# A change to a kernel

A Trainium2 kernel in Tile for eight cores. Each change is traced through the code before it is run; then its result is given, and at the end why.

## The inputs

From the reference program:

~~~python
D_MODEL = 1024
BATCH = 1
SEQ = 256
DEPTH = 2
CHUNK = 64
EPS = 1e-6
N_BRANCHES = 2
D_CONV = D_MODEL
CONV_KERNEL = 31
D_POOL = D_MODEL
POOL_WINDOWS = (2, 4, 8, 16)
N_POOL_GROUPS = len(POOL_WINDOWS)
POOL_GROUP = D_POOL // N_POOL_GROUPS
D_IN = 2 * D_CONV + D_POOL + N_BRANCHES * D_MODEL
N_MOD = 6
PEER_HEADS = 8
PEER_NKEYS = 128
PEER_EXPERTS = PEER_NKEYS * PEER_NKEYS
PEER_DKEY = 256
PEER_DHALF = PEER_DKEY // 2
PEER_TOPK = 16
PEER_BLOCK = 128
kernel_name = "hybrid_gated_conv_pool_peer_encoder"
_drawn_inputs = setup_float32
def setup_float32(seed: int = 0) -> dict:
    key = jax.random.key(0)
    ks = jax.random.split(key, 24)
    f32 = jnp.float32
    L, D = DEPTH, D_MODEL
    nrm = lambda k, shape, s: jax.random.normal(k, shape, f32) * s
    return {
        "x": nrm(ks[0], (BATCH, SEQ, D), 1.0),
        "c": nrm(ks[1], (BATCH, D), 1.0),
        "ada_w": nrm(ks[2], (L, D, N_MOD * D), 0.5 * D ** -0.5),
        "ada_b": nrm(ks[3], (L, N_MOD * D), 0.02),
        "norm1_g": 1.0 + nrm(ks[4], (L, D), 0.05),
        "w_in": nrm(ks[5], (L, D, D_IN), D ** -0.5),
        "b_in": nrm(ks[6], (L, D_IN), 0.02),
        "conv_w": nrm(ks[7], (L, CONV_KERNEL, D_CONV), CONV_KERNEL ** -0.5),
        "conv_b": nrm(ks[8], (L, D_CONV), 0.02),
        "conv_ln_g": 1.0 + nrm(ks[9], (L, D_CONV), 0.05),
        "conv_ln_b": nrm(ks[10], (L, D_CONV), 0.02),
        "w_conv_out": nrm(ks[11], (L, D_CONV, D), D_CONV ** -0.5),
        "pool_w": nrm(ks[12], (L, N_POOL_GROUPS, POOL_GROUP, POOL_GROUP), POOL_GROUP ** -0.5),
        "pool_scale": 0.5 + nrm(ks[13], (L, D_POOL), 0.1),
        "w_out": nrm(ks[14], (L, D, D), D ** -0.5),
        "b_out": nrm(ks[15], (L, D), 0.02),
        "norm2_g": 1.0 + nrm(ks[16], (L, D), 0.05),
        "peer_wq": nrm(ks[17], (L, D, PEER_HEADS * PEER_DKEY), D ** -0.5),
        "peer_keys": nrm(ks[18], (L, PEER_HEADS, 2, PEER_NKEYS, PEER_DHALF), PEER_DHALF ** -0.5),
        "peer_u": nrm(ks[19], (L, PEER_EXPERTS, D), D ** -0.5),
        "peer_v": nrm(ks[20], (L, PEER_EXPERTS, D), 1.0),
        "final_g": 1.0 + nrm(ks[21], (D,), 0.05),
    }
def setup_float32(seed=0):
    import zlib
    import numpy as np
    out = dict(_drawn_inputs(seed))
    spreads = {}
    factors = {'b_in': 3.423, 'conv_b': 2.781, 'conv_ln_b': 3.377}
    for name, (base, spread) in spreads.items():
        noise = np.random.default_rng([zlib.crc32(name.encode()), seed]).standard_normal(out[name].shape)
        drawn = base * np.exp(spread * noise) if base else spread * noise
        out[name] = __import__('jax').numpy.asarray(drawn.astype(out[name].dtype))
    for name, factor in factors.items():
        out[name] = (out[name] * factor).astype(out[name].dtype)
    return out
def setup_inputs():
    return {k: jnp.asarray(v).astype(jnp.bfloat16) for k, v in setup_float32(0).items()}
~~~

## The kernel

This version passes the check below. Parts that the changes do not touch are left out, as marked.

~~~python
import numpy as np
import ml_dtypes
from concourse import mybir
import concourse.bass as bass
BF = mybir.dt.bfloat16
F32 = mybir.dt.float32
H16 = mybir.dt.float16
I32 = mybir.dt.int32
A = mybir.AluOpType
F = mybir.ActivationFunctionType
X = mybir.AxisListType.X
RG = [list(range(8))]
# ... lines 13 to 43 left out
def kernel(tc, ins, outs):
    nc = tc.nc
    ins = {k: v[tuple(slice(None) for _ in v.shape)] for k, v in ins.items()}
# ... lines 47 to 49 left out
    oh_d = nc.inline_tensor(np.eye(8, dtype=np.float32), name="onehots")
# ... lines 51 to 69 left out
    with ExitStack() as es:
        cp = es.enter_context(tc.sbuf_pool(name="const", bufs=1))
        wp = es.enter_context(tc.sbuf_pool(name="w", bufs=1))
# ... lines 73 to 75 left out
        def ps(tag, shape, dt=F32, bufs=2):
            return pp.tile(shape, dt, name=tag, tag=tag, bufs=bufs)
# ... lines 78 to 81 left out
        def after(name):
            later(lambda: gate_by.append(marks[name]), name)
# ... lines 84 to 103 left out
        def load_ada(l, hs=(0, 1, 2)):
            if "ada" not in W[l]:
                W[l]["ada"] = wp.tile([128, 6144], BF, name=f"ada{l}", tag="ada")
            for h in hs:
                q = slice(2048 * h, 2048 * h + 2048)
                ld(W[l]["ada"][:, q], ins["ada_w"][l][:, q], 512 * KB)
        def load_win(l, ns=(0, 1, 2, 3)):
            if "win" not in W[l]:
                W[l]["win"] = wp.tile([128, 4, 8, 128], BF, name=f"win{l}", tag="win")
# ... lines 113 to 119 left out
        def load_wpp(l):
            src = ins["w_in"][l].rearrange("(k p) (j q) -> p k j q", p=128, q=1024)
            t = wp.tile([128, 8, 256], BF, name=f"wpp{l}", tag="wn", bufs=2)
            ld(t[:], src[:, :, 2, bass.ds((pid // 2) * 256, 256)], 512 * KB)
            W[l]["wpp"] = t
            t = wp.tile([128, 2, 128], BF, name=f"plw{l}", tag="plw", bufs=1)
            ld(t[:], ins["pool_w"][l, 0].rearrange("(h p) q -> p h q", p=128), 64 * KB)
            W[l]["plw"] = t
        def load_sq(l, nm, key):
            t = wp.tile([128, 8, 128], BF, name=f"{nm}{l}", tag=nm, bufs=1)
# ... lines 130 to 133 left out
        def load_wq(l):
            t = wp.tile([128, 8, 256], BF, name=f"wq{l}", tag="wn", bufs=2)
            ld(t[:], ins["peer_wq"][l].rearrange("(k p) q -> p k q", p=128), 512 * KB)
            W[l]["wq"] = t
            t = wp.tile([128, 2, 128], BF, name=f"keys{l}", tag="keys", bufs=1)
            ld(t[:], ins["peer_keys"][l, 0].rearrange("s n k -> n s k"), 64 * KB)
            W[l]["keys"] = t
        def load_u(l, i):
            t = wp.tile([128, 1024], BF, name=f"un{l}_{i}", tag="un", bufs=6)
            ld(t[:], ins["peer_u"][l, i * 128 : (i + 1) * 128, :], 256 * KB)
            W[l].setdefault("un", []).append(t)
        def load_v(l, i):
            t = wp.tile([128, 1024], BF, name=f"v{l}_{i}", tag="v", bufs=16)
            ld(t[:], ins["peer_v"][l, i * 128 : (i + 1) * 128, :], 256 * KB)
            W[l].setdefault("v", []).append(t)
        spq = []
        def later(fn, *need):
            spq.append((fn, need))
# ... lines 152 to 168 left out
        def table(f):
            S.activation(dmy[:], dmy[:], f)
# ... lines 171 to 177 left out
        table(F.Sigmoid)
        xnat = []
        for b in range(2):
            t = wp.tile([128, 1024], BF, name=f"xnat{b}", tag="v", bufs=16)
            ld(t[:], ins["x"][0, b * 128 : (b + 1) * 128, :], 256 * KB)
            xnat.append(t)
        pid = nc.sync.partition_id()
        load_win(0, (0, 1))
        for l in range(2):
            rowload(
                "b", "b_in", ins["b_in"][l].rearrange("(j q) -> j q", q=1024)[:, bass.ds(pid * 128, 128)], 5, q=dma
            )
        load_wpp(0)
        load_win(0, (2, 3))
        lim[0] = 1024 * KB
        blob_t = cp.tile([128, blob.shape[1]], I32, name="blob")
        load_ada(0, (1, 2))
        oh = cp.tile([128, 8], F32, name="oh")
        xin = cp.tile([128, 2, 128], BF, name="xin")
        dma(xin[:], ins["x"][0].rearrange("(b p) d -> p b d", p=128)[:, :, bass.ds(pid * 128, 128)])
        dma(oh[:], oh_d[bass.ds(pid, 1), :].broadcast_to([128, 8]))
        load_wq(0)
        ld(blob_t[:], blob_d[:], 400 * KB)
        for i in range(4):
            load_u(0, i)
        lim[0] = 1024 * KB
        band = cp.tile([128, 2, 256], BF, name="band")
        ld(band[:], band_d[bass.ds(pid // 2, 1)].rearrange("o (h p) t -> p (o h) t", p=128), 128 * KB)
        load_sq(0, "wco", "w_conv_out")
        load_u(0, 4)
        load_u(0, 5)
        load_sq(0, "wo", "w_out")
        for i in range(6, 10):
            later(lambda i=i: load_u(0, i), f"u0_{i - 6}")
        later(lambda: load_ada(1), "mod0")
        later(lambda: load_win(1, (0, 1)), "z0")
        for i in (10, 11):
            later(lambda i=i: load_u(0, i), f"u0_{i - 6}")
        after("pl00")
        later(lambda: lim.__setitem__(0, 768 * KB))
        for i in range(12, 16):
            later(lambda i=i: load_u(0, i), f"u0_{i - 6}")
        for i in range(8):
# ... lines 221 to 229 stand in the diff
            for f in fns:
                later(f)
            for i in vs:
                later(lambda i=i: load_v(1, i), "v0_1")
            for i in us:
                later(lambda i=i: load_u(1, i), f"u0_{i + 10}" if i < 6 else f"u1_{i - 6}")
        later_l1("g01", (0, 1), ())
        later_l1("ob00", (2, 3), ())
# ... lines 238 to 250 stand in the diff
        iot = blob_t[:, 0:256]
        cmpt = blob_t[:, 256:512].bitcast(BF)
        iob = blob_t[:, 512:576].bitcast(BF)
        iota8 = cp.tile([128, 128, 8], BF, name="iota8")
        codes = blob_t[:, 576 : 576 + NCELL]
        def tile_i(shape, dt, name, tag=None, bufs=1):
            return ip.tile(shape, dt, name=name, tag=tag or name, bufs=bufs)
        class Chan:
            def __init__(self, l):
                R = self.R = {}
                p = "r_"
                if l == 0:
                    xa = tile_i([128, 2, 8, 128], H16, "xga")
                    self.xga = xa
                    R["sga0"] = tile_i([128, 8, 1], F32, "sga0")
                    R["sga1"] = tile_i([128, 8, 1], F32, "sga1")
                else:
                    xo = tile_i([128, 2, 8, 128], BF, "xo", "x0")
                    R["sgf0"] = tile_i([128, 8, 1], F32, "sgf0")
                    R["sgf1"] = tile_i([128, 8, 1], F32, "sgf1")
                if l == 0:
                    R["s4"] = tile_i([128, 8, 4], F32, f"s4g{l}", "s4g")
                    R["s4n"] = tile_i([128, 8, 2], F32, "s4n")
                    R["sgb"] = tile_i([128, 8, 2], F32, f"sgb{l}", "sgb")
                    for n in ("sv", "y", "xgb"):
                        R[n] = tile_i([128, 8, 256], H16, f"{n}g{l}", f"{n}g")
                else:
                    R["s41"] = tile_i([128, 8, 2], F32, f"s4g{l}", "s4g")
                    for b in range(2):
                        R[f"sgb{b}"] = tile_i([128, 8, 1], F32, f"sgb{l}{b}")
                    for n in ("sv", "y", "xgb"):
                        R[n] = tile_i([128, 2, 8, 128], H16, f"{n}g{l}", f"{n}g")
                for b in range(2):
                    R[f"pr{b}"] = tile_i([16, 3, 8, 16], F32, f"pr{l}{b}", f"pr{b}")
                    R[f"gr{b}"] = tile_i([128, 8, 256], H16, f"gr{l}{b}", f"gr{b}")
                    R[f"or{b}"] = tile_i([128, 8, 128], H16, f"or{l}{b}", f"or{b}")
                names = list(R)
                aps = {n: R[n][:] for n in names if l == 0 or n not in ("sv", "y", "xgb")}
                if l:
                    for n in ("sv", "y", "xgb"):
                        for b in range(2):
                            aps[f"{n}{b}"] = R[n][:, b]
# ... lines 293 to 296 left out
                if l == 0:
                    for n, r, w in (("mga", "gr1", 16), ("mgb", "gr0", 32), ("mgc", "sv", 48)):
# ... lines 299 to 327 left out
        S.activation(csg[:], cin[:], F.Sigmoid)
# ... lines 329 to 337 left out
        def diag(l, js, eng="v"):
            if "dg" not in W[l]:
                W[l]["dg"] = wp.tile([128, 31, 128], BF, name=f"dg{l}", tag="dg", bufs=1)
            for j in js:
# ... lines 342 to 344 left out
                else:
                    S.activation(o, idb[:], F.Copy, scale=c)
# ... lines 347 to 356 left out
        def rowbc2(rt, tag="sm"):
# ... lines 358 to 366 left out
        def evac(eng, out, in_):
            return S.activation(out, in_, F.Copy) if eng == "a" else V.tensor_copy(out, in_)
        def mod_send(l, a, b, name):
            ada = W[l]["ada"]
            mp = ps("sm", [128, 48])
            for i in range(a, b):
                T.matmul(mp[:, i - a : i - a + 1], ada[:, i * 128 : (i + 1) * 128], cact[:], start=True, stop=True)
# ... lines 374 to 411 left out
        def bias_z(l, ns=(0, 1, 2, 3)):
            d = W[l]
            bp = ps("sm", [128, 4])
            if "bz" not in d:
                d["bz"] = tile_i([128, 4], F32, f"bz{l}")
            w, o = ro["b_in"]
            for n in ns:
                for k in range(8):
                    T.matmul(bp[:, n : n + 1], d["win"][:, n, k, :], d["sh1"][:, k : k + 1], start=(k == 0), stop=(k == 7))
            for n in ns:
                c = o + 5 * l + (1, 0, 3, 4)[n]
                V.tensor_add(d["bz"][:, n : n + 1], bp[:, n : n + 1], colb[:, c : c + 1])
# ... lines 424 to 428 left out
        def pool_t(l, e0="a", e1="a"):
            d = W[l]
            d["wpt"] = wp.tile([128, 2, 1024], BF, name=f"wpt{l}", tag="wpt", bufs=1)
            for h, e in ((0, e0), (1, e1)):
                tr8(lambda k: d["wpp"][:, k, h * 128 : (h + 1) * 128], e, d["wpt"][:, h, :])
        def pool_w(l, engs="aa"):
            d = W[l]
            d["wpool"] = wp.tile([128, 8, 128], H16, name=f"wpoolh{l}", tag="wpool", bufs=1)
# ... lines 437 to 451 left out
        def keys_t(l, e0="a", e1="v"):
            d = W[l]
            d["wqt"] = wp.tile([128, 2, 1024], BF, name=f"wqt{l}", tag="wpt", bufs=1)
            for h, e in ((0, e0), (1, e1)):
                tr8(lambda k: d["wq"][:, k, h * 128 : (h + 1) * 128], e, d["wqt"][:, h, :])
            kp = ps("sm", [128, 256], BF)
            for h in range(2):
                T.transpose(kp[:, h * 128 : (h + 1) * 128], d["keys"][:, h, :], idb[:])
            d["kt"] = wp.tile([128, 2, 128], BF, name=f"kt{l}", tag="kt", bufs=1)
            evac(e1, d["kt"][:].rearrange("p h n -> p (h n)"), kp[:])
        def keys_w(l, qs):
            d = W[l]
            if "wka" not in d:
                d["wka"] = wp.tile([128, 8, 256], H16, name=f"wka{l}", tag="wka", bufs=1)
            for q in qs:
                mpp = ps("tr", [128, 2, 256])
                for kk in range(2):
                    k = 2 * q + kk
                    for h in range(2):
                        T.matmul(
                            mpp[:, kk, h * 128 : (h + 1) * 128],
                            d["wqt"][:, h, k * 128 : (k + 1) * 128],
                            d["kt"][:, h, :],
                            start=True,
                            stop=True,
                        )
                k = 2 * q
                if q % 2:
                    V.tensor_tensor(
                        d["wka"][:, k : k + 2, :],
                        mpp[:],
                        d["A2"][:, k : k + 2].unsqueeze(2).broadcast_to([128, 2, 256]),
                        A.mult,
                    )
                else:
                    for kk in range(2):
                        S.activation(d["wka"][:, k + kk, :], mpp[:, kk], F.Copy, scale=d["A2"][:, k + kk : k + kk + 1])
        def keys_b(l):
            d = W[l]
            qp = ps("sm", [128, 2])
# ... lines 492 to 502 left out
            bp = ps("sm", [128, 256])
# ... lines 504 to 512 left out
            S.activation(d["bs"][:], bp[:], F.Copy)
# ... lines 514 to 516 left out
        def U(n, engs="av"):
            for j in range(n):
                l, i = uq_.pop(0)
                t = wp.tile([128, 8, 128], BF, name=f"ut{l}_{i}", tag="ut", bufs=16)
                un = W[l]["un"][i]
                tr8(lambda k: un[:, k * 128 : (k + 1) * 128], engs[j % len(engs)], t[:].rearrange("p k e -> p (k e)"))
                W[l].setdefault("ut", []).append(t)
                done.add(f"u{l}_{i}")
                pump()
        xr = tile_i([128, 256], F32, "xr")
        def sumsq(bs, n, x=xr):
            sq = tile_i([128, 256], BF, f"sq{n}", "sq", 2)
            st = tile_i([128, 2], F32, f"st{n}", "st", 2)
            sp = ps("sm", [128, 2])
            lo, hi = bs[0] * 128, bs[-1] * 128 + 128
            S.activation(sq[:, lo:hi], x[:, lo:hi], F.Square)
# ... lines 533 to 536 left out
        FILL = {}
        def fill(key):
            for f in FILL.get(key, ()):
# ... lines 540 to 575 left out
        def row_rms(l, rt, lo, hi):
            d = front(l)
            rb_p = ps("sm", [128, 256])
            for b in range(lo // 128, hi // 128):
                rowbc(rb_p[:, b * 128 : (b + 1) * 128], rt[:, b : b + 1])
            S.activation(d["rb"][:, lo:hi], rb_p[:, lo:hi], F.Copy)
# ... lines 582 to 584 left out
        def zsig(l, n, lo, hi):
            d = W[l]
            S.activation(d["sg"][:, max(n - 1, 0), lo:hi], d["zz"][:, n, lo:hi], F.Sigmoid, bias=d["bz"][:, n : n + 1])
# ... lines 588 to 597 left out
        def conv_mm(l, lo, hi, js):
            d = W[l]
            if 0 in js:
                d[f"cv{lo}"] = ps("sm", [128, 256])
# ... lines 602 to 604 left out
        def conv_out(l, lo, hi):
# ... lines 606 to 608 left out
            S.activation(d["uq"][:, lo:hi], cv[:, lo:hi], F.Square, bias=col("cb", l))
        def mixer(l, rt, zv, zlo):
# ... lines 611 to 613 left out
            if l == 0:
                cb_p = ps("sm", [128, 128], BF)
                T.transpose(cb_p[:], rb_[:], idb[:])
                V.tensor_copy(colb[:], cb_p[:])
                bias_z(0, (0, 1))
                diag(0, range(9, 13))
            row_rms(l, rt, zlo, 256)
            for n in (2, 3):
                dst[n] = ps("mm", [128, 256])
# ... lines 623 to 632 left out
            sp = ps("sm", [128, 4])
# ... lines 634 to 639 left out
            if l == 0:
                bias_z(0, (2, 3))
# ... lines 642 to 649 left out
            mu = rowbc2(ms, "mm")
# ... lines 651 to 656 left out
            rsb = rowbc2(rs, "mm")
# ... lines 658 to 662 left out
            S.activation(nsg[:], nn[:], F.Sigmoid, bias=col("lb", l), scale=col("lg", l))
# ... lines 664 to 670 left out
            for b in range(2):
                zq = ps("mm", [128, 128])
# ... lines 673 to 676 left out
                S.activation(pt[:, b, :], zq[:], F.Copy, scale=rt[:, b : b + 1])
            fill((l, "sv2"))
            po = ps("mm", [128, 256])
# ... lines 680 to 684 left out
            cp_ = ps("mm", [128, 256])
            for k in range(8):
                T.matmul(cp_[:], d["wco"][:, k, :], svg[:, k, :], start=(k == 0), stop=(k == 7))
            warm(3, l)
            y = tile_i([128, 256], H16, f"y{l}", "nf")
            V.tensor_mul(y[:], cp_[:], sg[:, 1, :])
# ... lines 691 to 696 left out
            op = ps("mm", [128, 256])
# ... lines 698 to 707 left out
            table(F.Gelu)
# ... lines 709 to 726 left out
        def conv_mm_h(l, b, js):
            d = W[l]
            if 0 in js:
                d[f"cv{b}"] = ps("sm", [128, 128])
            for j in js:
                T.matmul(
                    d[f"cv{b}"][:], d["dg"][:, j, :], d["up"][:, b * 128 + j : b * 128 + 128 + j], start=(j == 0), stop=(j == 30)
                )
# ... lines 735 to 738 left out
        def stats(l, b, name):
            d, h = W[l], half(b)
            sp = ps("sm", [128, 2])
# ... lines 742 to 746 left out
        def z23(l, lo, hi):
            d = W[l]
            t = ps("mm", [128, 2, hi - lo])
            for n in (2, 3):
                for k in range(8):
                    T.matmul(t[:, n - 2, :], d["win"][:, n, k, :], d["hA"][:, k, lo:hi], start=(k == 0), stop=(k == 7))
            V.tensor_tensor(
                d["zz"][:, 2:4, lo:hi], t[:], d["rb"][:, lo:hi].unsqueeze(1).broadcast_to([128, 2, hi - lo]), A.mult
            )
            for n in (2, 3):
                zsig(l, n, lo, hi)
        def ln_a(l, b):
            d, h = W[l], half(b)
            ms = tile_i([128, 2], F32, f"ms{l}{b}")
            V.tensor_reduce(ms[:], d[f"s4g{b}"].rearrange("p r b -> p b r"), axis=X, op=A.add)
            mu = ps("mm", [128, 128])
            rowbc(mu[:], ms[:, 0:1])
            vr = tile_i([128, 1], F32, f"vr{l}{b}")
            V.tensor_mul(vr[:], ms[:, 0:1], ms[:, 0:1])
            V.tensor_sub(vr[:], ms[:, 1:2], vr[:])
            rs = tile_i([128, 1], F32, f"rs{l}{b}")
            rms(rs[:], vr[:])
            V.tensor_sub(d["cen"][:, h], d["uc"][:, h], mu[:])
            d[f"rs{b}"] = rs
        def ln_b(l, b):
            d, h = W[l], half(b)
            rsb = ps("mm", [128, 128])
            rowbc(rsb[:], d[f"rs{b}"][:])
            nn, nf, nsg, sv = (d[n][:, h] for n in ("nn", "nf", "nsg", "sv"))
            V.tensor_mul(nn, d["cen"][:, h], rsb[:])
            S.activation(nsg, nn, F.Sigmoid, bias=col("lb", l), scale=col("lg", l))
            V.tensor_scalar(nf, nn, col("lg", l), col("lb", l), A.mult, A.add)
            mark(f"sv{l}{b}", V.tensor_mul(sv, nf, nsg))
            d[f"svg{b}"] = ch.gather(f"sv{b}", sv)
        def pool(l, b, rt):
            d, h = W[l], half(b)
            zq = ps("mm", [128, 128])
            for k in range(8):
                T.matmul(zq[:], d["hA"][:, k, h], d["wpool"][:, k, :], start=(k == 0), stop=(k == 7))
            S.activation(d["pt"][:, b, :], zq[:], F.Copy, scale=rt[:, b : b + 1])
        def pool_out(l, b):
            d, h = W[l], half(b)
            po = ps("mm", [128, 128])
            for q in range(b + 1):
                T.matmul(po[:], d["pt"][:, q, :], band[:, q, h], start=(q == 0), stop=(q == b))
            V.scalar_tensor_tensor(d["yp"][:, h], po[:], col("psc", l), d["sg"][:, 2, h], A.mult, A.mult)
        def cpart(l, b):
            d, h = W[l], half(b)
            cp_ = ps("mm", [128, 128])
            for k in range(8):
                T.matmul(cp_[:], d["wco"][:, k, :], d[f"svg{b}"][:, k, :], start=(k == 0), stop=(k == 7))
            V.tensor_mul(d["y"][:, h], cp_[:], d["sg"][:, 1, h])
            mark(f"y{l}{b}", V.tensor_add(d["yb"][:, h], d["y"][:, h], d["yp"][:, h]))
            d[f"yg{b}"] = ch.gather(f"y{b}", d["yb"][:, h])
            V.tensor_scalar(d["xa"][:, h], xr[:, h], d["gb"][:], None, A.add)
        def dpart(l, b):
            d, h = W[l], half(b)
            op = ps("mm", [128, 128])
            for k in range(8):
                T.matmul(op[:], d["wo"][:, k, :], d[f"yg{b}"][:, k, :], start=(k == 0), stop=(k == 7))
            mark(f"xb{l}{b}", V.scalar_tensor_tensor(d["xb"][:, h], op[:], d["g1"][:], d["xa"][:, h], A.mult, A.add))
            d[f"xgb{b}"] = ch.gather(f"xgb{b}", d["xb"][:, h])
            st = sumsq((b,), f"b{l}{b}", d["xb"])
            d[f"sgb{b}"] = ch.gather(f"sgb{b}", st)
            V.scalar_tensor_tensor(xr[:, h], op[:], d["g1"][:], d["xa"][:, h], A.mult, A.add)
        def topk_keys(l, b, s, between=None):
            sf = s[:].rearrange("p h n -> p (h n)")
            V.scalar_tensor_tensor(sf.bitcast(I32), sf.bitcast(I32), -128, iot, A.bitwise_and, A.bitwise_or)
            t16 = tile_i([128, 2, 16], F32, f"t16{l}{b}", "t16", 2)
            s2 = tile_i([128, 2, 128], F32, f"s2{l}{b}", "f1", 2)
            for h in range(2):
                V.max(t16[:, h, 0:8], s[:, h, :])
            if between:
                between()
            for h in range(2):
                V.match_replace(s2[:, h, :], t16[:, h, 0:8], s[:, h, :], -3e38)
            for h in range(2):
                V.max(t16[:, h, 8:16], s2[:, h, :])
            return t16
        def topk_pairs(l, b, t16):
            cd = tile_i([128, NCELL], F32, f"cd{l}{b}", "cd")
            o = 0
            for a0, a1, nb in CELLS:
                na = a1 - a0
                V.tensor_tensor(
                    cd[:, o : o + na * nb].rearrange("p (a b) -> p a b", b=nb),
                    t16[:, 0, a0:a1].unsqueeze(2).broadcast_to([128, na, nb]),
                    t16[:, 1, 0:nb].unsqueeze(1).broadcast_to([128, na, nb]),
                    A.add,
                )
                o += na * nb
            ci = cd[:].bitcast(I32)
            V.scalar_tensor_tensor(ci, ci, -256, codes, A.bitwise_and, A.bitwise_or)
            c16 = tile_i([128, 16], F32, f"c16{l}{b}", "c16", 2)
# ... lines 841 to 873 left out
        def topk_send(l, b, plex):
            pl, ex = plex
            rz = tile_i([128, 1], F32, f"rz{l}{b}", "rz", 2)
            V.tensor_reduce(rz[:], ex[:], axis=X, op=A.add)
            V.reciprocal(rz[:], rz[:])
            i = V.tensor_scalar(pl[:, 2, :], ex[:], rz[:], None, A.mult)
            mark(f"pl{l}{b}", i)
            return ch.a2a(f"pr{b}", pl[:], "R (S q) j k -> S q j R k")
        def oh_views(oog):
            return [oog[:, j].rearrange("p a c -> p (a c)").rearrange("p (n q) -> p n q", q=16) for j in range(3)]
        def keys_in(l, b, pr):
            kp = ps("sm", [128, 3, 16])
            for j in range(3):
                T.transpose(kp[:, j, :], pr[:, j].rearrange("q r k -> q (r k)"), idf[:16, :16])
            ks = tile_i([128, 3, 16], H16, f"ks{l}{b}", "ks", 2)
            V.tensor_copy(ks[:], kp[:])
            W[l][f"ks{b}"] = ks
        def onehots(l, b, pr, oog, js, hs_=(0, 1)):
            if f"ks{b}" not in W[l]:
                keys_in(l, b, pr)
            ks = W[l][f"ks{b}"]
            o = oh_views(oog)
            for h in hs_:
                hs = slice(8 * h, 8 * h + 8)
                for j in js:
                    V.tensor_tensor(
                        o[j][:, :, hs],
                        iota8[:],
                        ks[:, j, hs].unsqueeze(1).broadcast_to([128, 128, 8]),
                        A.is_equal,
                    )
                V.tensor_tensor(o[0][:, :, hs], o[0][:, :, hs], ks[:, 2, hs].unsqueeze(1).broadcast_to([128, 128, 8]), A.mult)
        def g_mm(l, b, oog, engs="avav", ws=range(4)):
            o1, o2, gs = oh_views(oog)
            for w in ws:
                gp = ps("tr", [128, 4, 128])
                for q in range(4):
                    T.matmul(gp[:, q, :], o2[:, :, 4 * w + q], o1[:, :, 4 * w + q], start=True, stop=True)
                i = evac(engs[w], gs[:, :, 4 * w : 4 * w + 4].rearrange("p i q -> p q i"), gp[:])
            if 3 in ws:
                mark(f"g{l}{b}", i)
                return ch.a2a(f"gr{b}", gs.rearrange("p (s i) q -> p s (i q)", s=8), "R p S f -> S p R f")
# ... lines 916 to 930 left out
        def out_send(l, b, banks):
            ob = tile_i([128, 8, 128], H16, f"ob{l}{b}", "ob")
            obf = ob[:].rearrange("p s f -> p (s f)")
            if b:
                S.activation(obf[:, 0:512], banks[0], F.Copy)
            else:
                V.tensor_copy(obf[:, 0:512], banks[0])
            mark(f"ob{l}{b}", S.activation(obf[:, 512:1024], banks[1], F.Copy))
            return ch.a2a(f"or{b}", ob[:], "R p S f -> S p R f")
        def out_sum(l, b, orr):
            xs = ps("sm", [128, 128])
# ... lines 942 to 945 left out
        def peer0(l):
# ... lines 947 to 961 left out
            sp0, sp1 = ps("sm", [128, 256])[:], ps("tr", [128, 256])[:]
# ... lines 963 to 965 left out
            S.activation(rb[:], rb_p[:], F.Copy)
# ... lines 967 to 975 left out
            for k in range(8):
                S.activation(
                    h2[:, k, :], h2[:, k, :], F.Identity, scale=d["A2"][:, k : k + 1], bias=d["sh2"][:, k : k + 1]
# ... lines 979 to 982 left out
            first = [ps("mm", [128, 256])[:], ps("mm", [128, 256])[:], vq[:, 0:256], vq[:, 512:768]]
            for k in range(8):
                if k == 4:
                    fill((l, "u1"))
                for e in range(4):
                    T.matmul(first[e], d["ut"][e][:, k, :], h2[:, k, :], start=(k == 0), stop=(k == 7))
            for e in range(4):
                S.activation(act[:, e, :], first[e], F.Gelu)
            def u_mm(i, mid=None):
                ap = ps("mm", [128, 2, 256])
                for e in range(2):
                    if e and mid:
                        mid()
                    for k in range(8):
                        T.matmul(ap[:, e, :], d["ut"][2 * i + e][:, k, :], h2[:, k, :], start=(k == 0), stop=(k == 7))
                S.activation(act[:, 2 * i : 2 * i + 2, :], ap[:], F.Gelu)
            oog = wp.tile([128, 3, 16, 128], H16, name=f"oog{l}", tag="ada")
            t0 = topk_keys(l, 0, s0)
            p0 = topk_pairs(l, 0, t0)
            s1 = score_out(1, sp1)
            res = {}
            def send0():
                res["pr0"] = topk_send(l, 0, p0)
            t1 = topk_keys(l, 1, s1, send0)
            pr0 = res["pr0"]
            diag(1, range(14), "g")
            kin, gat = 3, 5
            def half0():
                keys_in(l, 0, pr0)
                onehots(l, 0, pr0, oog, (1, 0))
                res["p1"] = topk_pairs(l, 1, t1)
            for i in range(2, 8):
# ... lines 1015 to 1017 left out
                if i == gat:
                    u_mm(i, lambda: g_mm(l, 0, oog, "aaaa", (0, 1)))
                    pr1 = topk_send(l, 1, res["p1"])
                    diag(1, range(14, 31))
                    gr0 = g_mm(l, 0, oog, "aaaa", (2, 3))
                elif i == 6:
                    u_mm(i, lambda: keys_in(l, 1, pr1))
                else:
                    u_mm(i)
            return oog, act, gr0, pr1
        def peer1(l, c1, d1):
# ... lines 1029 to 1033 left out
            def start(b):
# ... lines 1035 to 1037 left out
                rms(rt[:, b : b + 1], ss[:])
                sp = ps("tr", [128, 256])
                for k in range(8):
                    T.matmul(sp[:], xg[:, k, :], d["wka"][:, k, :], start=(k == 0), stop=(k == 7))
                rb_p = ps("sm", [128, 128])
                rowbc(rb_p[:], rt[:, b : b + 1])
                S.activation(rb[:, h], rb_p[:], F.Copy)
                s = tile_i([128, 2, 128], F32, f"s{l}{b}", "s", 2)
                V.scalar_tensor_tensor(
                    s[:].rearrange("p h n -> p (h n)"), sp[:], rt[:, b : b + 1], d["bs"][:], A.mult, A.add
                )
                for k in (0, 2):
                    V.tensor_tensor(
                        h2[:, k : k + 2, h], xg[:, k : k + 2, :], rb[:, h].unsqueeze(1).broadcast_to([128, 2, 128]), A.mult
                    )
                for k in range(4, 8):
                    G.tensor_tensor(h2[:, k, h], xg[:, k, :], rb[:, h], A.mult)
                for k in range(8):
                    a2, sh = d["A2"][:, k : k + 1], d["sh2"][:, k : k + 1]
                    if k % 2:
                        V.tensor_scalar(h2[:, k, h], h2[:, k, h], a2, sh, A.mult, A.add)
                    else:
                        S.activation(h2[:, k, h], h2[:, k, h], F.Identity, scale=a2, bias=sh)
                return s
            def u_mm(b, c, mid=None):
                ap = ps("mm", [128, 4, 128])
                for e in range(4):
                    if e == 2 and mid:
                        mid()
                    for k in range(8):
                        T.matmul(ap[:, e, :], d["ut"][4 * c + e][:, k, :], h2[:, k, half(b)], start=(k == 0), stop=(k == 7))
                S.activation(act[:, 4 * c : 4 * c + 4, half(b)], ap[:], F.Gelu)
            s0 = start(0)
            c1()
            fill((l, "u0"))
            vq = ps("vo", [128, 1024], bufs=1)
            first = [ps("mm", [128, 128])[:], ps("mm", [128, 128])[:], vq[:, 0:128], vq[:, 512:640]]
            for k in range(8):
                if k == 4:
                    fill((l, "u1"))
                for e in range(4):
                    T.matmul(first[e], d["ut"][e][:, k, :], h2[:, k, 0:128], start=(k == 0), stop=(k == 7))
# ... lines 1080 to 1109 stand in the diff
            oog, act, gr0, pr1 = front
            fill((l, "g"))
            onehots(l, 1, pr1, oog, (1, 0), (0,))
            gate(act, 0, gr0, (0, 1))
            onehots(l, 1, pr1, oog, (1, 0), (1,))
            gate(act, 0, gr0, (2, 3))
            vo = ps("vo", [128, 1024], bufs=1)
            bk0 = [vo[:, 0:512], vo[:, 512:1024]]
            def v0(*rng):
                v_mm(l, act, 0, bk0, range(*rng))
            def v1(*rng):
                v_mm(l, act, 1, bk1, range(*rng))
            v0(2)
            for w in range(4):
                v0(2 + w, 3 + w)
                gr1 = g_mm(l, 1, oog, "aaaa", (w,))
            if l == 0:
                mod_first(1)
                mod_rest(1)
                v0(6, 8)
                pool_t(1, "a", "v")
                v0(8, 10)
# ... lines 1132 to 1157 stand in the diff
                v1(8, 11)
                tail(0)
                v1(11, 13)
            for n in range(2):
                v_mm(l, act, 1, bk1, range(13, 16), (n,))
            done.add(f"v{l}_1")
            pump()
            if l:
                table(F.Sigmoid)
            or1 = out_send(l, 1, bk1)
            fill((l, "or"))
            out_sum(l, 1, or1)
            fill((l, "os"))
            tail(1)
        mod_send(0, 0, 16, "mga")
        cols_p = ps("sm", [128, 128], BF)
        T.transpose(cols_p[:], ra[:], idb[:])
        V.tensor_copy(cols[:], cols_p[:])
        V.tensor_copy(idf, idb[:])
        diag(0, range(5))
        diag(0, range(24, 31), "g")
        ssx = tile_i([128, 2], F32, "ssx")
        sqx = tile_i([128, 1024], BF, "sqx", "zz")
        mod_first(0)
        for b in range(2):
            tr8(lambda k: xnat[b][:, k * 128 : (k + 1) * 128], "va"[b], x0[:, b].rearrange("p k t -> p (k t)"))
        for b in range(2):
            S.activation(sqx[:], xnat[b][:], F.Square, scale=1.0 / 32, accum_out=ssx[:, b : b + 1])
        wt = ps("vo", [128, 1024], bufs=1)
        for _ in range(3):
            T.matmul(wt[:, 0:512], idb[:], xnat[0][:, 0:512], start=True, stop=True)
        rt0 = tile_i([128, 2], F32, "rt0")
        W[0]["hA"] = tile_i([128, 8, 256], H16, "hA0", "hA")
        for k in range(8):
            o, i = W[0]["hA"][:, k, :].rearrange("p (b t) -> p b t", b=2), x0[:, :, k, :]
            V.tensor_scalar(o, i, W[0]["A1"][:, k : k + 1], None, A.mult)
        diag(0, range(5, 9))
        rms(rt0[:], ssx[:])
        diag(0, range(20, 24), "a")
        def residual():
            x_p = ps("tr", [128, 256], BF)
            for b in range(2):
                T.transpose(x_p[:, b * 128 : (b + 1) * 128], xin[:, b, :], idb[:])
            V.tensor_copy(xr[:], x_p[:])
        FILL[(0, "preconv")] = [lambda: diag(0, range(15, 20)), lambda: pool_t(0, "a", "v")]
        FILL[(0, "ln")] = [lambda: mod_send(0, 16, 48, "mgb")]
        FILL[(0, "rs")] = [lambda: pool_w(0)]
        FILL[(0, "sv")] = [residual, lambda: mod_rest(0), lambda: U(1, "a")]
        FILL[(0, "sv2")] = [lambda: keys_t(0, "a", "v")]
        FILL[(0, "sv3")] = [lambda: U(1, "v")]
        FILL[(0, "y")] = [lambda: keys_w(0, range(4)), lambda: U(1, "a")]
        FILL[(0, "xb")] = [lambda: keys_b(0), lambda: U(2, "a"), lambda: warm(1, 0)]
# ... lines 1210 to 1212 left out
        FILL[(0, "u1")] = [lambda: U(1, "a")]
        FILL[(0, "u2")] = [lambda: U(2, "a")]
        FILL[(0, "u3")] = [lambda: U(2, "a"), lambda: mod_send(1, 0, 48, "mgc")]
        FILL[(0, "u4")] = [lambda: U(2, "a")]
        FILL[(0, "u5")] = [lambda: U(2, "a")]
        FILL[(0, "u6")] = [lambda: U(2, "a")]
# ... lines 1219 to 1224 left out
            V.tensor_copy(xb[:], xr[:, bsl])
            st = sumsq((b,), f"a{b}")
            st_a[b] = ch.gather(f"sga{b}", st)
            ch.gather(f"xga{b}", xb[:])
            if b == 0:
                rt_half(0)
                scale_x(1, lambda b: xga[:, b], (0,))
        xga = ch.xga
        ssa = tile_i([128, 2], F32, "ssa")
        def rt_half(b):
            V.tensor_reduce(ssa[:, b : b + 1], st_a[b].rearrange("p r b -> p b r"), axis=X, op=A.add)
            rms(rta[:, b : b + 1], ssa[:, b : b + 1])
        def front_z():
            zn["zv"] = ps("vo", [128, 1024], bufs=1)
            zn["dst"] = {0: zn["zv"][:, 0:256], 1: zn["zv"][:, 512:768]}
            z_mm(1, zn["dst"], (0, 1), 0, 128)
            row_rms(1, rta, 0, 128)
            glu_h(1, zn["dst"], (0,))
        def front_conv():
            conv_mm_h(1, 0, range(31))
            conv_out_h(1, 0)
            z23(1, 0, 128)
        FILL[(0, "or")] = [front_conv]
        FILL[(0, "os")] = [lambda: stats(1, 0, "s4n")]
        second(0, peer0(0), tail0)
        ch.close()
        ch = Chan(1)
        pool(1, 0, rta)
        pool_out(1, 0)
        ln_a(1, 0)
        for k in range(8):
            o, i, a1 = W[1]["hA"][:, k, 128:256], xga[:, 1, k, :], W[1]["A1"][:, k : k + 1]
            if k % 2:
                S.activation(o, i, F.Copy, scale=a1)
            else:
                V.tensor_scalar(o, i, a1, None, A.mult)
            if k == 2:
                rt_half(1)
        U(1, "a")
        ln_b(1, 0)
        z_mm(1, zn["dst"], (0, 1), 128, 256)
# ... lines 1266 to 1287 stand in the diff
        FILL[(1, "u5")] = [lambda: U(1, "a")]
        FILL[(1, "u6")] = [lambda: U(1, "a")]
        def tail1(b):
            bsl = slice(b * 128, (b + 1) * 128)
            xf = tile_i([128, 128], BF, f"xf{b}", "xf", 2)
            V.tensor_scalar(xf[:], xr[:, bsl], col("fg", 0), None, A.mult)
            st = sumsq((b,), f"f{b}")
            tp = ps("sm", [128, 128], BF)
            T.transpose(tp[:], xf[:], idb[:])
            xt = tile_i([128, 128], BF, f"xt{b}", "xt", 2)
            V.tensor_copy(xt[:], tp[:])
            sg = ch.gather(f"sgf{b}", st)
            xo = ch.gather(f"xo{b}", xt[:])
            st_a[b] = (xo, sg)
            if b:
                finish(1)
        def finish(b):
            xo, sg = st_a[b]
            ss = tile_i([128, 1], F32, f"ssf{b}")
            V.tensor_reduce(ss[:], sg.rearrange("p r b -> p b r"), axis=X, op=A.add)
            rt = tile_i([128, 1], F32, f"rtf{b}")
            rms(rt[:], ss[:])
            yo = tile_i([128, 1024], BF, f"yo{b}", "or0" if b else "sgm")
            xof = xo.rearrange("p r d -> p (r d)")
            V.tensor_scalar(yo[:, 0:768], xof[:, 0:768], rt[:], None, A.mult)
# ... lines 1313 to 1317 stand in the diff
~~~

## The check

Each version is built for the chip and then run in the instruction-level simulator with its race detector on. The run must end, and the outputs must be finite and agree with the reference within bounds. A version can fail by a data race, a semaphore race, a deadlock, NaN or inf, wrong values, a read of memory that it has not written, or a refusal by the build. The simulator fills memory that was never written with NaN and refuses most reads of bytes that still belong to an earlier tile. Tile gives a tile its slot at its first write; tiles of one tag take their slots in the order in which the code first writes them, while other ready work may be reordered; a deadlock over slots is found when the kernel is built.

## Change 1, to the kernel above

~~~diff
--- before.py
+++ after.py
@@ -221,9 +221,11 @@
             later(lambda i=i: load_v(0, i))
         later(lambda: load_wpp(1), "pool0")
         later(lambda: load_wq(1), "keys0")
-        for i in range(8, 16):
+        for i in range(8, 12):
             later(lambda i=i: load_v(0, i))
         later(lambda: load_win(1, (2, 3)))
+        for i in range(12, 16):
+            later(lambda i=i: load_v(0, i))
         later(lambda: lim.__setitem__(0, 512 * KB))
         def later_l1(name, us, vs, *fns):
             after(name)
@@ -238,13 +240,12 @@
         later_l1("sta0", (4,), ())
         later_l1("ob01", (5,), (), lambda: load_sq(1, "wco", "w_conv_out"))
         later_l1("sta1", (6,), (), lambda: load_sq(1, "wo", "w_out"))
-        later_l1("sv10", (7, 8), (0,))
-        later_l1("y10", (), (1, 2))
-        later_l1("s411", (9,), (3,))
-        later_l1("stb10", (10,), (4,))
-        later_l1("sv11", (11,), (5,))
-        later_l1("y11", (), (6, 7))
-        later_l1("stb11", (12, 13, 14, 15), (8,))
+        later_l1("sv10", (7,), (0,))
+        later_l1("y10", (8,), ())
+        later_l1("stb10", (9, 10), (1,))
+        later_l1("sv11", (11,), (2,))
+        later_l1("y11", (), (3, 4))
+        later_l1("stb11", (12, 13, 14, 15), (5, 6, 7, 8))
         later_l1("pl10", (), range(9, 16))
         idf_t = cp.tile([128, 128], F32, name="idf")
         idf = idf_t[:]
@@ -1080,30 +1081,28 @@
             for e in range(4):
                 S.activation(act[:, e, 0:128], first[e], F.Gelu)
             t0 = topk_keys(l, 0, s0)
-            d1()
             p0 = topk_pairs(l, 0, t0)
             fill((l, "u2"))
             u_mm(0, 1)
+            d1()
+            pr0 = topk_send(l, 0, p0)
             fill((l, "u3"))
+            u_mm(0, 2)
             s1 = start(1)
-            u_mm(0, 2)
-            res = {}
-            def send0():
-                res["pr0"] = topk_send(l, 0, p0)
-            t1 = topk_keys(l, 1, s1, send0)
-            pr0 = res["pr0"]
+            t1 = topk_keys(l, 1, s1)
             fill((l, "u4"))
+            oog = wp.tile([128, 3, 16, 128], H16, name=f"oog{l}", tag="ada")
+            keys_in(l, 0, pr0)
+            onehots(l, 0, pr0, oog, (1, 0))
+            p1 = topk_pairs(l, 1, t1)
             u_mm(1, 0)
             fill((l, "u5"))
-            u_mm(1, 1, lambda: keys_in(l, 0, pr0))
-            oog = wp.tile([128, 3, 16, 128], H16, name=f"oog{l}", tag="ada")
-            onehots(l, 0, pr0, oog, (1, 0))
-            p1 = topk_pairs(l, 1, t1)
+            u_mm(1, 1)
             fill((l, "u6"))
-            u_mm(0, 3)
-            u_mm(1, 2, lambda: g_mm(l, 0, oog, "aaaa", (0, 1)))
+            u_mm(0, 3, lambda: g_mm(l, 0, oog, "aaaa", (0, 1)))
+            gr0 = g_mm(l, 0, oog, "aaaa", (2, 3))
+            u_mm(1, 2)
             pr1 = topk_send(l, 1, p1)
-            gr0 = g_mm(l, 0, oog, "aaaa", (2, 3))
             u_mm(1, 3, lambda: keys_in(l, 1, pr1))
             return oog, act, gr0, pr1
         def second(l, front, tail):
@@ -1132,26 +1131,27 @@
                 pool_w(1, "av")
                 v0(10, 12)
                 keys_t(1, "a", "a")
-                v0(12, 16)
+                v0(12, 14)
+                bias_z(1)
+                v0(14, 16)
             else:
                 v0(6, 16)
             gate(act, 1, gr1)
             or0 = out_send(l, 0, bk0)
             bk1 = [ps("mm", [128, 512])[:], ps("mm", [128, 512])[:]]
             if l == 0:
-                v1(4)
-                bias_z(1)
+                v1(2)
+                keys_w(1, range(2))
+                v1(2, 4)
+                keys_w(1, range(2, 4))
                 out_sum(l, 0, or0)
                 v1(4, 6)
                 tail(0)
-                v1(6, 8)
-                keys_w(1, range(2))
-                v1(8, 9)
-                keys_w(1, range(2, 4))
-                v1(9, 10)
+                v1(6, 7)
                 keys_b(1)
+                v1(7, 9)
                 front_z()
-                v1(10, 13)
+                v1(9, 13)
             else:
                 v1(8)
                 out_sum(l, 0, or0)
@@ -1266,22 +1266,21 @@
         row_rms(1, rta, 128, 256)
         glu_h(1, zn["dst"], (1,))
         z23(1, 128, 256)
-        conv_mm_h(1, 1, range(16))
         cpart(1, 0)
-        conv_mm_h(1, 1, range(16, 31))
+        conv_mm_h(1, 1, range(31))
         conv_out_h(1, 1)
         U(1, "a")
         stats(1, 1, "s41")
+        dpart(1, 0)
         pool(1, 1, rta)
+        U(2, "av")
+        ln_a(1, 1)
         U(1, "a")
-        dpart(1, 0)
-        U(1, "v")
-        ln_a(1, 1)
-        table(F.Gelu)
-        U(1, "a")
-        ln_b(1, 1)
-        pool_out(1, 1)
-        FILL[(1, "u1")] = [lambda: U(1, "a")]
+        def c1():
+            ln_b(1, 1)
+            pool_out(1, 1)
+            table(F.Gelu)
+        FILL[(1, "u1")] = [lambda: U(1, "a"), lambda: cpart(1, 1)]
         FILL[(1, "u2")] = [lambda: U(2, "a")]
         FILL[(1, "u3")] = [lambda: U(4, "aava")]
         FILL[(1, "u4")] = [lambda: U(2, "a")]
@@ -1313,5 +1312,5 @@
             S.activation(yo[:, 768:1024], xof[:, 768:1024], F.Copy, scale=rt[:])
             dma(outs[0][0, b * 128 : (b + 1) * 128, :], yo[:])
         FILL[(1, "or")] = [lambda: finish(0)]
-        second(1, peer1(1, lambda: cpart(1, 1), lambda: dpart(1, 1)), tail1)
+        second(1, peer1(1, c1, lambda: dpart(1, 1)), tail1)
         ch.close()
~~~

### Trace

1. The diff, hunk by hunk.
 - Hunk 1 (load queue): `load_win(1, (2, 3))` moves ahead of `load_v(0, 12..15)`. Tags `win` and `v`.
 - Hunk 2: layer-1 loads are regrouped over the marks. The gate on `s411` goes. Tags `un` (6 slots) and `v` (16).
 - Hunk 3 (`peer1`): `d1()`, `topk_send(l, 0, p0)`, `start(1)`, the `oog` tile (tag `ada`), `keys_in`, `onehots` and `g_mm` move. The `gr0` exchange now precedes the `pr1` send.
 - Hunk 4 (`second`, layer 0): `bias_z(1)` (`sm`) moves before `v0(14, 16)`. `keys_w` (`tr`) moves before `out_sum`. The `v1` ranges are recut.
 - Hunk 5: `conv_mm_h` is merged; `dpart(1, 0)`, `pool` and the `U` calls move. `ln_b(1, 1)` and `pool_out(1, 1)` go into `c1`. `cpart(1, 1)` goes into fill `(1, "u1")`.
 - Hunk 6: the new `c1` is passed.

2. Hunk 1. Does `bias_z(1)` find all four parts of `win1`? `v0(12, 14)` uses `W[0]["v"][12]`, whose load is now queued after `load_win(1, (2, 3))`. If `pump` takes the queue from its head (its body is left out), any program that reaches that `v0` has emitted the window load. The other input `sh1` belongs to `mod_first(1)`/`mod_rest(1)`, called before `v0(6, 8)`. The tile `win1` was already opened by the `"z0"` entry, so no new slot demand arises.

3. Hunk 2, completeness. U tiles: g01 gives 0,1; ob00 2,3; sta0 4; ob01 5; sta1 6; then 7; 8; 9,10; 11; 12–15. All 16 appear once. V tiles: 0; 1; 2; 3,4; 5–8; 9–15. All 16 once.

4. Is every `un` tile emitted before `U` indexes it? Load i≥6 needs `u1_{i-6}`. Running the layer-1 calls, with the queue taken from its head:
 - First `U(1)`: index 0, which frees load 6. `ln_b(1, 0)` marks sv10: v 0 is emitted, and load 7 waits for `u1_1`.
 - `U(1)` after `conv_out_h(1, 1)`: index 1, load 7. Mark y10 exists since `cpart(1, 0)`; load 8 waits for `u1_2`.
 - `U(2, "av")`: indices 2,3. Load 8, then the stb10 group (its mark name comes from `sumsq`, whose marking line is left out; `dpart(1, 0)` now stands before), v 1, load 9. Load 10 waits for `u1_4`.
 - `U(1)` after `ln_a`: index 4, load 10.
 - `c1`: mark sv11, v 2; load 11 waits for `u1_5`.
 - Fill u1: index 5 (loaded by ob01), then load 11. `cpart(1, 1)` marks y11, releasing v 3,4.
 - Fill u2: indices 6,7, both emitted. `d1()` gives stb11: v 5–8 and loads 12,13. Send 0 marks pl10.
 - Fill u3: indices 8–11, all emitted; 8 and 9 done release loads 14,15.
 - Fills u4, u5, u6: indices 12,13; 14; 15.
 The sum is 1+1+2+1+1+2+4+2+1+1 = 16. Nothing is indexed early, and no gated load feeds its own gate.

5. Are the `ut` tiles present at each use? `first` needs 0–3: five exist. `u_mm(0, 1)` needs 4–7: eight exist after u2. `u_mm(0, 2)` needs 8–11: twelve after u3. `u_mm(0, 3)` needs 12–15 and stands after u6: sixteen. The half-1 calls 0, 1, 2 and 3 need 0–15, and (1, 3) is last. Every chunk of both halves of `act` is written once.

6. Values across the `peer1` moves. `start(1)` consumes the layer's second-half gathers, which `dpart(1, 1)` makes in `d1()`, now after `u_mm(0, 1)` and before `start(1)`. `dpart(1, 1)` reads `d["yg1"]` and `d["xa"][:, h]`, both produced by `cpart(1, 1)` in fill u1, earlier. `cpart(1, 1)` reads `svg1` from `ln_b(1, 1)` and `yp` from `pool_out(1, 1)`, both in `c1`. `pool_out` needs `pt` halves 0 and 1, from `pool(1, 0)` and `pool(1, 1)`. `ln_b(1, 1)` needs `rs1` and `cen` from `ln_a(1, 1)`. All precede.

7. PSUM slots in fill u1, the sharpest place. `first = [ps("mm", ...), ps("mm", ...), ...]` holds both `mm` slots (bufs=2) from k=0 until the Gelu after k=7. At k=4, `cpart` asks for `cp_ = ps("mm", [128, 128])`, a third. Does this deadlock? `cp_` waits for a release of `first[0]`, which needs matmuls k=4..7 and the Gelu. Those read only `ut[0..3]` and `h2[:, k, 0:128]`; none reads anything from `cpart`. They write tiles that already own slots, so they are ready work and may be scheduled past the blocked `cp_` matmul. First writes within tag `mm` stay in order: first[0], first[1], `cp_`, then the `ap` of `u_mm(0, 1)`. The wait graph is `cp_` → Gelu → k=7, with no edge back. A cycle would need strict code order on TensorE, which Tile does not impose. Open groups stay intact too, as `cp_` sits in a bank of its own once granted; the Trainium skill's PSUM page limits a clearing first matmul to the bank it writes.

8. Other `mm` users: `rsb` in `ln_b` and `po` in `pool_out` precede `first` and are consumed at once. `op` in `dpart(1, 1)` follows `u_mm(0, 1)`, whose tile is freed by its Gelu; no group is half open there. In layer 0 `bk1` holds both `mm` slots through `v1`. What stands between uses `sm` (`keys_b`, `out_sum`, `row_rms`), `tr` (`keys_w`) or `vo` (`front_z`, after `out_send(l, 0, bk0)` drains `bk0`). None needs `mm` as printed, and parts of `tail0` and `keys_b` are left out.

9. `keys_w(1)` earlier: it reads `wqt` and `kt` from `keys_t(1, "a", "a")`, before `v0(12, 14)`, and `A2` from the modulation calls. `wka0` was last read in layer 0's scoring. `front_z` still follows `tail(0)`, which runs `rt_half(0)` and `scale_x`.

10. `oog` is allocated earlier under `ada`. The previous holder is layer 0's `oog`, last read in `g_mm(0, 1)` and its exchange in `second(0, ...)`, long before. `onehots(l, 0, ...)` writes planes 1 and 0 before `g_mm`. `g_mm` with `ws=(0, 1)` runs inside `u_mm(0, 3)`, (2, 3) directly after, filling plane 2. `onehots(l, 1, ...)` overwrites planes only in `second`, where dependency tracking holds it behind the reads.

11. Rotating tiles: `s`, `t16` and `ks` have two slots for two halves. `cd` has one, and `topk_pairs(l, 1, t1)` stands after the first half is finished. `topk_keys` without `between` just drops the call, which is made beforehand; `pr0` comes straight from `topk_send`.

12. Channel order. Old gathers ran y0, s41, xgb0, sgb0, sv1, y1, xgb1, sgb1, pr0; the new code keeps that. Only `gr0` and `pr1` swap. They have different names and receive tiles (`gr0`, `pr1`), and every core runs the same code. The internals of `a2a` are left out.

13. Conv and table: `conv_mm_h(1, 1, range(31))` keeps start at j=0 and stop at j=30 in one bank. Moving `table(F.Gelu)` after the sigmoid of `ln_b` changes only the dummy activation's place, and every function used was already used.

14. Weighing. No printed line gives a missing producer, a wrong index or an illegal operand. The riskiest new access is the third `mm` tile inside `first`; it closes because k=4..7 write already owned tiles and depend on nothing in `cpart`. Second comes the `gr0`/`pr1` swap, with unseen channel code. The forecast is a pass, with a slot deadlock at build as the main alternative.

Verdict before the run: it passes the check (chance of passing: 77 in 100).

### Result

The version deadlocked.

~~~text
concourse.bass_interp.DeadlockException: Deadlock detected!
Tile mm_2223 (needed by I-2224, InstMatmult from kernel.py::798) is waiting for a slot of tag 'mm' (without tag= or offset=, a tile's tag is its name) of pool 'ps' (bufs=2); all of that tag's slots are held by mm_2192, mm_2193.
If the tiles on a line above must be live at the same time, raise bufs= for their tag or give some of them another tag.
Core 0, ins I-2225, InstMatmult from kernel.py::798 deadlocked waiting for instruction I-2224, InstMatmult from kernel.py::798 to start in instruction I-2225
Core 0, ins I-2226, InstMatmult from kernel.py::798 deadlocked waiting for instruction I-2225, InstMatmult from kernel.py::798 to start in instruction I-2226
Core 0, ins I-2232, InstTensorTensor from kernel.py::799 deadlocked waiting for instruction I-2231, InstMatmult from kernel.py::798 to complete in instruction I-2232
Core 0, ins I-2233, InstTensorTensor from kernel.py::800 deadlocked waiting for instruction I-2232, InstTensorTensor from kernel.py::799 to complete in instruction I-2233
Core 0, ins I-2235, InstDMACopy from kernel.py::90 deadlocked waiting for instruction I-2233, InstTensorTen
~~~

## Trying a fix

The message blocks `mm_2223`, first written by matmul I-2224 of line 798, behind `mm_2192` and `mm_2193`. I-2224 to I-2231 are `cpart`'s eight matmuls, with its multiply and add as I-2232 and I-2233. Counting back over one `U` with one load (13 numbers) and the 16 matmuls of k=0..3 reaches the two `mm` tiles of `first`. The change put `cpart(1, 1)` into fill u1, at k=4, while their releasing Gelus stand after k=7. Step 7 relied on k=4..7 overtaking the blocked `cp_`; the run refutes that. The cut message does not show what stops them. Kept in tag `mm`, `cp_` must be requested where `mm` is free, after `svg1` and before `dpart(1, 1)`. The start of fill u2 fits, after the Gelus and with `y1` sent early. The other printed fills and `mid` calls inside open `mm` tiles request `tr` or `sm`.

~~~diff
--- before.py
+++ after.py
@@ -1281,6 +1281,6 @@
             pool_out(1, 1)
             table(F.Gelu)
-        FILL[(1, "u1")] = [lambda: U(1, "a"), lambda: cpart(1, 1)]
-        FILL[(1, "u2")] = [lambda: U(2, "a")]
+        FILL[(1, "u1")] = [lambda: U(1, "a")]
+        FILL[(1, "u2")] = [lambda: cpart(1, 1), lambda: U(2, "a")]
         FILL[(1, "u3")] = [lambda: U(4, "aava")]
         FILL[(1, "u4")] = [lambda: U(2, "a")]
~~~

At fill u2 all four readers of `first` precede `cp_`, so its slot depends only on earlier code. `cpart(1, 1)` still precedes `dpart(1, 1)`, and the gather order stays y1, xgb1, sgb1, pr0. Mark y11 now comes just before U tiles 6 and 7, whose loads do not depend on it; v 3 and 4 merely enter the queue later. The remaining risk is a fault hidden behind the deadlock, chiefly in the unseen exchange code with `gr0` before `pr1`. Chance of passing: 85 in 100.

The patched version passed the check.

The pass confirms that `cpart(1, 1)` at the start of fill u2 gets its slot, and the check found no second fault; the patched version was not run on a chip. The patch cures the fault and gives up only the placement of `cpart(1, 1)` among the matmuls of `first`. The 13 numbers for one `U`, and its use of `tr`, are guesses at the left-out `tr8`. No printed place needs the same mend.

## Why change 1 failed

The deciding rule, borne out by the two runs, is that under `tc.manual_schedule`, which keeps TensorE in the order written, a matmul blocked on a slot is not bypassed by the later TensorE work that would free it. That the matmuls of k = 4 to 7 were themselves held is inferred from this. Before the change `c1` was `lambda: cpart(1, 1)`, and `c1()` ran before `first` was allocated, so both `mm` slots could still come free.

On a chip. The build stops while the instructions are being ordered, so no program exists and nothing reaches a chip.

The trace in hindsight. Step 7 reached the exact place, counted three `mm` tiles against two slots, and then closed it wrongly. That other ready work may be reordered does not hold on an engine whose order `tc.manual_schedule` fixes: there the scheduler does not step around a blocked slot request. Its "no edge back" rested on dismissing the code order on TensorE, and the run shows that this dismissal was wrong here.

The printed code showed the warning: `fill((l, "u1"))` sits inside the open loop, and the failing diff added a call there that requests `cp_ = ps("mm", [128, 128])`.

Step 14 repeated the false closure as the ground for a pass, though it named a slot deadlock as the main alternative. Step 8 checked the other `mm` users only outside this loop, which did not help. The channel order that step 12 traced, and the load order of step 4 with mark y11 moved to fill u2, gave the patched version no trouble.

To carry over. When a call is moved into a fill that runs inside an open accumulation loop, count the live tiles of each PSUM tag at that point. If the call's tile needs a slot whose release depends on later matmuls of the loop, and `tc.manual_schedule` keeps TensorE in the order written, forecast a deadlock and do not rely on reordering.
